# Placement of the FFN input prefetch into reused SBUF at the hand-over from the last attention pass to the FFN

A Trainium2 kernel in raw Bass for eight cores, reviewed for correctness before it was run.

## The reference

~~~python
import jax, jax.numpy as jnp
from jax import lax
import numpy as np
D_MODEL = 2048
BATCH = 4
SEQ = 4096
DEPTH = 1
HEAD_DIM = 64
ATTN_WIDTH = D_MODEL // 2
CONV_WIDTH_CH = D_MODEL - ATTN_WIDTH
N_Q_HEADS = ATTN_WIDTH // HEAD_DIM
N_KV_HEADS = 4
GROUP = N_Q_HEADS // N_KV_HEADS
KV_WIDTH = N_KV_HEADS * HEAD_DIM
N_CONV_GROUPS = CONV_WIDTH_CH // HEAD_DIM
CONV_WIDTH = 3
WINDOW = 128
ROT_DIM = HEAD_DIM // 4
ROPE_THETA = 500000.0
D_FF = ((8 * D_MODEL // 3 + 255) // 256) * 256
IN_WIDTH = ATTN_WIDTH + 2 * KV_WIDTH + 3 * CONV_WIDTH_CH
SPLITS = [ATTN_WIDTH,
          ATTN_WIDTH + KV_WIDTH,
          ATTN_WIDTH + 2 * KV_WIDTH,
          ATTN_WIDTH + 2 * KV_WIDTH + CONV_WIDTH_CH,
          ATTN_WIDTH + 2 * KV_WIDTH + 2 * CONV_WIDTH_CH]
ATTN_SCALE = HEAD_DIM ** -0.5
DEEPNORM_ALPHA = (2 * DEPTH) ** 0.25
DEEPNORM_BETA = (8 * DEPTH) ** -0.25
LN_EPS = 1e-5
RMS_EPS = 1e-6
kernel_name = "hymba_conv_swa_sink_deepnorm_layer"
def _layer_norm(x, g, b):
    xf = x.astype(jnp.float32)
    mu = jnp.mean(xf, axis=-1, keepdims=True)
    var = jnp.mean(jnp.square(xf - mu), axis=-1, keepdims=True)
    y = (xf - mu) * lax.rsqrt(var + LN_EPS)
    return (y * g.astype(jnp.float32) + b.astype(jnp.float32)).astype(x.dtype)
def _rms_norm(x, g):
    xf = x.astype(jnp.float32)
    y = xf * lax.rsqrt(jnp.mean(jnp.square(xf), axis=-1, keepdims=True) + RMS_EPS)
    return (y * g.astype(jnp.float32)).astype(x.dtype)
def _partial_rope(t, positions):
    inv_freq = ROPE_THETA ** (-jnp.arange(0, ROT_DIM, 2, dtype=jnp.float32) / ROT_DIM)
    ang = positions.astype(jnp.float32)[..., None] * inv_freq
    cos = jnp.cos(ang)[:, :, None, :]
    sin = jnp.sin(ang)[:, :, None, :]
    tr = t[..., :ROT_DIM].astype(jnp.float32)
    t1, t2 = tr[..., :ROT_DIM // 2], tr[..., ROT_DIM // 2:]
    rot = jnp.concatenate([t1 * cos - t2 * sin, t2 * cos + t1 * sin], axis=-1).astype(t.dtype)
    return jnp.concatenate([rot, t[..., ROT_DIM:]], axis=-1)
def _sliding_window_attention(q, k, v, sinks):
    b, s = q.shape[0], q.shape[1]
    nb = s // WINDOW
    qb = q.reshape(b, nb, WINDOW, N_KV_HEADS, GROUP, HEAD_DIM)
    kb = k.reshape(b, nb, WINDOW, N_KV_HEADS, HEAD_DIM)
    vb = v.reshape(b, nb, WINDOW, N_KV_HEADS, HEAD_DIM)
    def with_prev(t):
        prev = jnp.concatenate([jnp.zeros_like(t[:, :1]), t[:, :-1]], axis=1)
        return jnp.concatenate([prev, t], axis=2)
    kk, vv = with_prev(kb), with_prev(vb)
    scores = jnp.einsum('bnqhgd,bnkhd->bnhgqk', qb, kk,
                        preferred_element_type=jnp.float32) * ATTN_SCALE
    qi = jnp.arange(WINDOW)[:, None]
    kj = jnp.arange(2 * WINDOW)[None, :]
    rel = qi + WINDOW - kj
    band = (rel >= 0) & (rel < WINDOW)
    first_block = (jnp.arange(nb) == 0)[:, None, None]
    valid = band[None] & ~(first_block & (kj < WINDOW)[None])
    scores = jnp.where(valid[None, :, None, None], scores, -jnp.inf)
    sink_col = jnp.broadcast_to(
        sinks.astype(jnp.float32).reshape(N_KV_HEADS, GROUP)[None, None, :, :, None, None],
        scores.shape[:-1] + (1,))
    probs = jax.nn.softmax(jnp.concatenate([scores, sink_col], axis=-1), axis=-1)[..., :-1]
    out = jnp.einsum('bnhgqk,bnkhd->bnqhgd', probs.astype(v.dtype), vv)
    return out.reshape(b, s, N_Q_HEADS * HEAD_DIM)
def _short_gated_conv(c_gate, b_gate, u, conv_w):
    z = c_gate * u
    s = z.shape[1]
    zp = jnp.pad(z, ((0, 0), (CONV_WIDTH - 1, 0), (0, 0)))
    y = conv_w[0] * zp[:, 0:s] + conv_w[1] * zp[:, 1:s + 1] + conv_w[2] * zp[:, 2:s + 2]
    return b_gate * y
def setup_inputs(seed: int = 0) -> dict:
    key = jax.random.key(seed)
    ks = jax.random.split(key, 16)
    f32 = jnp.float32
    x = jax.random.normal(ks[0], (BATCH, SEQ, D_MODEL), f32)
    offset = jax.random.randint(ks[1], (BATCH, 1), 0, 1024, dtype=jnp.int32)
    positions = (offset + jnp.arange(SEQ, dtype=jnp.int32)[None, :]).astype(jnp.int32)
    w_in = jax.random.normal(ks[2], (DEPTH, D_MODEL, IN_WIDTH), f32) * D_MODEL ** -0.5
    conv_w = jax.random.normal(ks[3], (DEPTH, CONV_WIDTH, CONV_WIDTH_CH), f32) * CONV_WIDTH ** -0.5
    sinks = jax.random.normal(ks[4], (DEPTH, N_Q_HEADS), f32) * 0.5
    g_attn = 1.0 + 0.02 * jax.random.normal(ks[5], (DEPTH, ATTN_WIDTH), f32)
    g_conv = 1.0 + 0.02 * jax.random.normal(ks[6], (DEPTH, CONV_WIDTH_CH), f32)
    w_out = jax.random.normal(ks[7], (DEPTH, D_MODEL, D_MODEL), f32) * (DEEPNORM_BETA * D_MODEL ** -0.5)
    ln1_g = 1.0 + 0.02 * jax.random.normal(ks[8], (DEPTH, D_MODEL), f32)
    ln1_b = 0.02 * jax.random.normal(ks[9], (DEPTH, D_MODEL), f32)
    w_gate = jax.random.normal(ks[10], (DEPTH, D_MODEL, D_FF), f32) * D_MODEL ** -0.5
    w_up = jax.random.normal(ks[11], (DEPTH, D_MODEL, D_FF), f32) * D_MODEL ** -0.5
    w_down = jax.random.normal(ks[12], (DEPTH, D_FF, D_MODEL), f32) * (DEEPNORM_BETA * D_FF ** -0.5)
    ln2_g = 1.0 + 0.02 * jax.random.normal(ks[13], (DEPTH, D_MODEL), f32)
    ln2_b = 0.02 * jax.random.normal(ks[14], (DEPTH, D_MODEL), f32)
    return {"x": x, "positions": positions, "w_in": w_in, "conv_w": conv_w,
            "sinks": sinks, "g_attn": g_attn, "g_conv": g_conv, "w_out": w_out,
            "ln1_g": ln1_g, "ln1_b": ln1_b, "w_gate": w_gate, "w_up": w_up,
            "w_down": w_down, "ln2_g": ln2_g, "ln2_b": ln2_b}
def reference(x, positions, w_in, conv_w, sinks, g_attn, g_conv, w_out,
              ln1_g, ln1_b, w_gate, w_up, w_down, ln2_g, ln2_b):
    b, s, _ = x.shape
    h = x
    for l in range(DEPTH):
        proj = h @ w_in[l]
        q, k, v, c_gate, b_gate, u = jnp.split(proj, SPLITS, axis=-1)
        q = _partial_rope(q.reshape(b, s, N_Q_HEADS, HEAD_DIM), positions)
        k = _partial_rope(k.reshape(b, s, N_KV_HEADS, HEAD_DIM), positions)
        v = v.reshape(b, s, N_KV_HEADS, HEAD_DIM)
        attn = _sliding_window_attention(q, k, v, sinks[l])
        conv = _short_gated_conv(c_gate, b_gate, u, conv_w[l])
        mixed = jnp.concatenate([_rms_norm(attn, g_attn[l]), _rms_norm(conv, g_conv[l])], axis=-1)
        mix_out = mixed @ w_out[l]
        h = _layer_norm(DEEPNORM_ALPHA * h + mix_out, ln1_g[l], ln1_b[l])
        ffn = (jax.nn.silu(h @ w_gate[l]) * (h @ w_up[l])) @ w_down[l]
        h = _layer_norm(DEEPNORM_ALPHA * h + ffn, ln2_g[l], ln2_b[l])
    return h
~~~

## The kernel before

This version read memory that it had not written, or went out of bounds:

~~~text
RuntimeError: Attempt to read data for sbuf tensor ob1_102 (id: 66) accessed memory that's potentially conflicting with
  - h1T_123 (line 169, 
~~~

~~~python
import numpy as np
import ml_dtypes
import concourse.bass as bass
import concourse.mybir as mybir
from concourse.bass_utils import run_bass_kernel_spmd
F32 = mybir.dt.float32
BF16 = mybir.dt.bfloat16
I32 = mybir.dt.int32
U8 = mybir.dt.uint8
ALU = mybir.AluOpType
AF = mybir.ActivationFunctionType
AX = mybir.AxisListType
D = 2048
DFF = 5632
NTILE = 17
TOK = NTILE * 128
ALPHA = 2.0 ** 0.25
ATTN_SCALE = 0.125
LN_EPS = 1e-5
RMS_EPS = 1e-6
TWO_PI = 6.283185307179586
C1 = 6.28125
C2 = float(np.float32(TWO_PI - C1))
C3 = float(np.float32(TWO_PI - C1 - C2))
NWS = 3
GRAN = 256
def _dsize(dt):
    return {F32: 4, BF16: 2, I32: 4, U8: 1}[dt]
class Op:
    __slots__ = ("eng", "fn", "r", "w", "dma", "inc", "seq")
    def __init__(self, eng, fn, r, w, dma):
        self.eng, self.fn, self.r, self.w, self.dma = eng, fn, r, w, dma
        self.inc = False
        self.seq = 0
class Prog:
    def __init__(self, nc):
        self.nc = nc
        self.ops = []
        self.E = {"pe": nc.tensor, "act": nc.scalar, "dve": nc.vector, "pool": nc.gpsimd, "sp": nc.sync}
    def add(self, eng, fn, r=(), w=(), dma=None):
        rk, wk = {}, {}
        for x in r:
            for k in (x.res if isinstance(x, View) else (x,)):
                rk[k] = True
                if isinstance(k, tuple) and k[0] == "ps":
                    wk[k] = True
        for x in w:
            for k in (x.res if isinstance(x, View) else (x,)):
                wk[k] = True
        self.ops.append(Op(eng, fn, tuple(rk), tuple(wk), dma))
    def emit(self, final_wait_eng="sp"):
        nc, ops = self.nc, self.ops
        n = len(ops)
        last_w, rd_eng, rd_dma = {}, {}, {}
        need = [None] * n
        for i, op in enumerate(ops):
            d = {}
            for k in op.r:
                j = last_w.get(k)
                if j is not None:
                    d[j] = True
            for k in op.w:
                j = last_w.get(k)
                if j is not None:
                    d[j] = True
                for j in rd_eng.get(k, {}).values():
                    d[j] = True
                for j in rd_dma.get(k, ()):
                    d[j] = True
            d.pop(i, None)
            for k in op.r:
                if op.dma is not None:
                    rd_dma.setdefault(k, []).append(i)
                else:
                    rd_eng.setdefault(k, {})[op.eng] = i
            for k in op.w:
                last_w[k] = i
                rd_eng[k] = {}
                rd_dma[k] = []
            lst = []
            for j in d:
                pj = ops[j]
                if pj.dma is None and pj.eng == op.eng and op.eng == "pe":
                    continue
                lst.append(j)
                if pj.dma is None:
                    pj.inc = True
            need[i] = lst
        cnt = {}
        for op in ops:
            if op.dma is not None:
                key = ("dma", op.dma)
                cnt[key] = cnt.get(key, 0) + 16
                op.seq = cnt[key]
            elif op.inc:
                cnt[op.eng] = cnt.get(op.eng, 0) + 1
                op.seq = cnt[op.eng]
        for k, v in cnt.items():
            assert v < 32000, (k, v)
        sems = {}
        def sem_of(op):
            key = ("dma", op.dma) if op.dma is not None else op.eng
            if key not in sems:
                sems[key] = nc.alloc_semaphore(f"s{len(sems)}")
            return sems[key]
        waited = {e: {} for e in self.E}
        nwait = 0
        for i, op in enumerate(ops):
            e = self.E[op.eng]
            wl = {}
            for j in need[i]:
                pj = ops[j]
                s = sem_of(pj)
                if pj.seq > wl.get(s, 0):
                    wl[s] = pj.seq
            for s, v in wl.items():
                if waited[op.eng].get(s, 0) < v:
                    e.wait_ge(s, v)
                    waited[op.eng][s] = v
                    nwait += 1
            ins = op.fn(e)
            if op.dma is not None:
                ins.then_inc(sem_of(op), 16)
            elif op.inc:
                ins.then_inc(sem_of(op), 1)
        fe = self.E[final_wait_eng]
        for key, v in cnt.items():
            if isinstance(key, tuple) and key[0] == "dma":
                fe.wait_ge(sems[key], v)
        self.stats = dict(n_ops=n, n_wait=nwait, n_sems=len(sems))
class View:
    __slots__ = ("ap", "res")
    def __init__(self, ap, res):
        self.ap, self.res = ap, res
def build():
    nc = bass.Bass("TRN2", target_bir_lowering=False)
    pr = Prog(nc)
    def din(name, shape, dt):
        return nc.dram_tensor(name, list(shape), dt, kind="ExternalInput")
    x_c = din("x_c", [TOK, D], F32)
    xT_c = din("xT_c", [NTILE, 128, 2048], F32)
    pos_c = din("pos_c", [128, NTILE], I32)
    w_qkv = din("w_qkv", [3, 128, 8192], F32)
    w_cbu = din("w_cbu", [8, 128, 6144], F32)
    w_out = din("w_out", [4, 128, 8192], F32)
    w_gu = din("w_gu", [22, 128, 8192], F32)
    w_down = din("w_down", [4, 4, 128, 5632], F32)
    cf_d = din("cf", [128, 64], F32)
    gattn_d = din("gattn", [1, 1024], F32)
    ln1g_d = din("ln1g", [1, D], F32)
    ln1b_d = din("ln1b", [1, D], F32)
    ln2g_d = din("ln2g", [1, D], F32)
    ln2b_d = din("ln2b", [1, D], F32)
    ident_d = din("ident", [128, 128], BF16)
    mask_d = din("masks", [128, 512], BF16)
    out_c = nc.dram_tensor("out_c", [2048, D], F32, kind="ExternalOutput")
    h1_d = nc.dram_tensor("h1_scr", [2048, D], F32, kind="Internal")
    h1T_d = nc.dram_tensor("h1T_scr", [4, 128, 8192], BF16, kind="Internal")
    total = int(nc.sbuf_bytes_remaining) - 64
    slab = nc.alloc_sbuf_tensor("slab", [128, total], U8)
    base = int(nc.lookup_mloc(slab).addr)
    addr = {}
    class Region:
        def __init__(self, lo, hi):
            self.o, self.hi = lo, hi
        def sb(self, name, free, dt):
            al = GRAN if free * _dsize(dt) >= 1024 else 32
            self.o = (self.o + al - 1) // al * al
            h = nc.alloc_sbuf_tensor_at(name, [128, free], dt, offset=base + self.o)
            addr[id(h)] = (self.o, _dsize(dt))
            self.o += free * _dsize(dt)
            assert self.o <= self.hi, (name, self.o, self.hi)
            return h
    R = Region(0, total)
    ident = R.sb("ident", 128, BF16)
    small = R.sb("small", 224, F32)
    wsl = [R.sb(f"w{i}", 8192, BF16) for i in range(NWS)]
    body = R.o
    A = Region(body, total)
    KT = A.sb("KT", 2 * 640, BF16)
    Vt = A.sb("Vt", 5 * 260, BF16)
    xT = A.sb("xT", 4 * 2048, BF16)
    ktok = [A.sb(f"ktok{i}", 256, BF16) for i in range(4)]
    rope_lo = (A.o + GRAN - 1) // GRAN * GRAN
    A.o = rope_lo
    ropeA = [A.sb(f"ropeA{i}", 128, F32) for i in range(2)]
    ropeB = [A.sb(f"ropeB{i}", 128, F32) for i in range(2)]
    gattn = A.sb("gattn", 1024, F32)
    masks = A.sb("masks", 512, BF16)
    cosT = A.sb("cosT", NTILE * 8, F32)
    snT = A.sb("snT", NTILE * 16, F32)
    zh = A.sb("zh", 16, F32)
    xhz = A.sb("xhz", 32, BF16)
    expsink = A.sb("expsink", 16, F32)
    A.o = max(A.o, body + 4 * 8192)
    wsl.append(A.sb("w3", 8192, BF16))
    qtok = [A.sb(f"qtok{i}", 1024, BF16) for i in range(4)]
    qT = A.sb("qT", 8 * 512, BF16)
    mT = A.sb("mT", 16 * 512, BF16)
    ones = A.sb("ones", 128, BF16)
    cf = A.sb("cf", 64, F32)
    junk = A.sb("junk", 512, BF16)
    lngb = A.sb("lngb", 2 * 2048, F32)
    xpA = A.sb("xpA", 2048, F32)
    at_ = lambda t: Region(addr[id(t)][0], total)
    xpQ = at_(qtok[0]).sb("xpQ", 2048, F32)
    assert addr[id(qtok[3])][0] == addr[id(qtok[0])][0] + 3 * 2048
    xpT = at_(qT).sb("xpT", 2048, F32)
    h1Ts = at_(mT).sb("h1Ts", 16 * 512, BF16)
    s_lo = A.o
    rows = [A.sb(f"rows{i}", 2048, F32) for i in range(4)]
    b_lo = A.o
    h1b = [A.sb(f"h1b{i}", 2048, BF16) for i in range(2)]
    xpB = at_(h1b[0]).sb("xpB", 2048, F32)
    S = Region(s_lo, b_lo)
    atok = [S.sb(f"atok{i}", 1024, F32) for i in range(2)]
    pT = [S.sb(f"pT{i}", 1024, BF16) for i in range(4)]
    mtok = [S.sb(f"mtok{i}", 1024, BF16) for i in range(2)]
    zc = [S.sb(f"zc{i}", 514, F32) for i in range(2)]
    sq = [S.sb(f"sq{i}", 512, BF16) for i in range(2)]
    rstd_c = S.sb("rstd_c", 512, F32)
    obuf = [S.sb("ob0", 512, F32), Region(rope_lo, rope_lo + 2048).sb("ob1", 512, F32)]
    S = Region(b_lo, total)
    usb = [S.sb(f"usb{i}", 512, F32) for i in range(2)]
    ybuf = [S.sb(f"y{i}", 512, F32) for i in range(2)]
    obuf += [S.sb(f"ob{i}", 512, F32) for i in range(2, 8)]
    s_hi = S.o
    xTh = Region(s_hi - 4096, s_hi).sb("xTh", 2048, BF16)
    P0 = Region(s_lo, b_lo)
    posi = P0.sb("posi", NTILE, I32)
    posf = P0.sb("posf", NTILE, F32)
    NA = NTILE * 8
    alo, ang, kf, rr, rc, mm_ = [P0.sb(n, NA, F32) for n in ("alo", "ang", "kf", "rr", "rc", "mm_")]
    ki = P0.sb("ki", NA, I32)
    F = Region(body, total)
    h1T = F.sb("h1T", 2 * 8192, BF16)
    assert F.o <= addr[id(wsl[3])][0]
    sg = F.sb("sg", 512, F32)
    actT = F.sb("actT", 22 * 1024, BF16)
    lngb2 = F.sb("lngb2", 2 * 2048, F32)
    rows2 = [F.sb(f"rowsf{i}", 2048, F32) for i in range(8)]
    ps = nc.alloc_psum_tensor("ps", [128, 8 * 512], F32)
    psb = ps.bitcast(BF16)
    psid = {id(ps): 4, id(psb): 2}
    cache = {}
    def V(t, off, dims, p0=0, npart=128):
        dims = [list(x) for x in dims]
        key = (id(t), off, tuple(map(tuple, dims)))
        res = cache.get(key)
        if res is None:
            starts = [off]
            for st, c in dims[:-1]:
                starts = [s + st * i for s in starts for i in range(c)]
            st, c = dims[-1]
            lo_, hi_ = min(0, st * (c - 1)), max(0, st * (c - 1))
            out = {}
            if id(t) in psid:
                z = psid[id(t)]
                for s in starts:
                    for b in range((s + lo_) * z // 2048, (s + hi_) * z // 2048 + 1):
                        out[("ps", b)] = True
            else:
                a0, z = addr[id(t)]
                for s in starts:
                    for g in range((a0 + (s + lo_) * z) // GRAN, (a0 + (s + hi_ + 1) * z - 1) // GRAN + 1):
                        out[g] = True
            res = cache[key] = tuple(out)
        Fr = t.shape[1]
        return View(bass.AP(t, p0 * Fr + off, [[Fr, npart]] + dims), res)
    def DAP(t, off, dims):
        return bass.AP(t, off, [list(x) for x in dims])
    def PS(b, off=0, n=512):
        return V(ps, b * 512 + off, [[1, n]])
    def sm(o, n=1):
        return V(small, o, [[1, n]])
    def mm(out, lhsT, rhs, start, stop):
        pr.add("pe", lambda e: e.matmul(out.ap, lhsT=lhsT.ap, rhs=rhs.ap, start=start, stop=stop), r=[lhsT, rhs], w=[out])
    def transpose(out, in_):
        idv = V(ident, 0, [[1, 128]])
        pr.add("pe", lambda e: e.transpose(out=out.ap, in_=in_.ap, identity=idv.ap), r=[in_, idv], w=[out])
    def act(out, in_, func, scale=1.0, bias=None, accum=None):
        kw = {}
        r, w = [in_], [out]
        if isinstance(scale, View):
            r.append(scale)
            kw["scale"] = scale.ap
        elif scale != 1.0:
            kw["scale"] = scale
        if bias is not None:
            r.append(bias)
            kw["bias"] = bias.ap
        if accum is not None:
            w.append(accum)
            kw["accum_out"] = accum.ap
        pr.add("act", lambda e: e.activation(out=out.ap, in_=in_.ap, func=func, **kw), r=r, w=w)
    def acopy(out, in_):
        pr.add("act", lambda e: e.copy(out=out.ap, in_=in_.ap), r=[in_], w=[out])
    def tt(out, in0, in1, op):
        pr.add("dve", lambda e: e.tensor_tensor(out=out.ap, in0=in0.ap, in1=in1.ap, op=op), r=[in0, in1], w=[out])
    def ts(out, in0, s1, s2, op0, op1=None):
        r = [in0] + [s for s in (s1, s2) if isinstance(s, View)]
        g = lambda s: s.ap if isinstance(s, View) else s
        if op1 is None:
            pr.add("dve", lambda e: e.tensor_scalar(out=out.ap, in0=in0.ap, scalar1=g(s1), scalar2=None, op0=op0), r=r, w=[out])
        else:
            pr.add("dve", lambda e: e.tensor_scalar(out=out.ap, in0=in0.ap, scalar1=g(s1), scalar2=g(s2), op0=op0, op1=op1), r=r, w=[out])
    def stt(out, in0, s, in1, op0, op1, accum=None):
        r = [in0, in1] + ([s] if isinstance(s, View) else [])
        w = [out] + ([accum] if accum is not None else [])
        sv = s.ap if isinstance(s, View) else s
        kw = {"accum_out": accum.ap} if accum is not None else {}
        pr.add("dve", lambda e: e.scalar_tensor_tensor(out=out.ap, in0=in0.ap, scalar=sv, in1=in1.ap, op0=op0, op1=op1, **kw), r=r, w=w)
    def dcopy(out, in_):
        pr.add("dve", lambda e: e.tensor_copy(out=out.ap, in_=in_.ap), r=[in_], w=[out])
    def memset(out, val):
        pr.add("dve", lambda e: e.memset(out.ap, val), w=[out])
    def load(eng, out, src, key, r=()):
        pr.add(eng, lambda e: e.dma_start(out=out.ap, in_=src), r=r, w=[out], dma=key)
    def store(dst, in_, key, w=()):
        pr.add("sp", lambda e: e.dma_start(out=dst, in_=in_.ap), r=[in_], w=w, dma=key)
    sm_next = [0]
    def smalloc(n=1):
        o = sm_next[0]
        sm_next[0] += n
        assert sm_next[0] <= 224
        return o
    ab_seq = [(w_, i) for p in range(4) for w_, n in (("qkv", 3), ("cbu", 8), ("out", 4)) for i in ((2, 0, 1) if w_ == "qkv" else range(n))]
    ab_n = [0, 0]
    def ab_load():
        i = ab_n[0]
        ab_n[0] += 1
        if i >= len(ab_seq):
            return
        w_, k = ab_seq[i]
        src = {"qkv": w_qkv, "cbu": w_cbu, "out": w_out}[w_][k, :, :]
        n = 6144 if w_ == "cbu" else 8192
        s = i % 4
        parts = 4 if i == 0 else (1 if w_ == "cbu" else 2)
        for h in range(parts):
            m = n // parts
            load("pool", V(wsl[s], h * m, [[1, m]]), src[:, h * m:(h + 1) * m], ("w", s, h))
    def ab_take():
        i = ab_n[1]
        ab_n[1] += 1
        return i % 4
    ws_i = [0]
    def wload(src, n):
        s = ws_i[0] % NWS
        ws_i[0] += 1
        load("pool", V(wsl[s], 0, [[1, n]]), src, ("w", s, 0))
        return s
    def xload(tile):
        if tile == 0:
            load("pool", V(xTh, 0, [[1, 2048]]), xT_c[0, :, :], ("xTh",))
        else:
            i = (tile - 1) % 4
            load("pool", V(xT, i * 2048, [[1, 2048]]), xT_c[tile, :, :], ("xT", i))
    full = lambda t, n: V(t, 0, [[1, n]])
    load("sp", full(posi, NTILE), pos_c.ap(), ("c", "posi"))
    load("sp", full(cf, 64), cf_d.ap(), ("c", "cf"))
    load("sp", full(ident, 128), ident_d.ap(), ("c", "ident"))
    load("sp", full(masks, 512), mask_d.ap(), ("c", "masks"))
    xload(0)
    ab_load()
    for t_ in range(1, 5):
        xload(t_)
    for _ in range(3):
        ab_load()
    memset(full(ones, 128), 1.0)
    memset(V(Vt, 64, [[65, 20]]), 1.0)
    EPS_RMS, EPS_LN = sm(smalloc()), sm(smalloc())
    memset(EPS_RMS, RMS_EPS)
    memset(EPS_LN, LN_EPS)
    a1 = lambda t: full(t, NA)
    dcopy(full(posf, NTILE), full(posi, NTILE))
    bcp = V(posf, 0, [[1, NTILE], [0, 8]])
    tt(V(ang, 0, [[8, NTILE], [1, 8]]), bcp, V(cf, 0, [[0, NTILE], [1, 8]]), ALU.mult)
    tt(V(alo, 0, [[8, NTILE], [1, 8]]), bcp, V(cf, 8, [[0, NTILE], [1, 8]]), ALU.mult)
    ts(a1(kf), a1(ang), 1.0 / TWO_PI, None, ALU.mult)
    dcopy(a1(ki), a1(kf))
    dcopy(a1(kf), a1(ki))
    stt(a1(rr), a1(kf), -C1, a1(ang), ALU.mult, ALU.add)
    stt(a1(rr), a1(kf), -C2, a1(rr), ALU.mult, ALU.add)
    stt(a1(rr), a1(kf), -C3, a1(rr), ALU.mult, ALU.add)
    tt(a1(rr), a1(rr), a1(alo), ALU.add)
    def wrap(t):
        ts(a1(mm_), a1(t), float(np.pi), -TWO_PI, ALU.is_gt, ALU.mult)
        tt(a1(t), a1(t), a1(mm_), ALU.add)
        ts(a1(mm_), a1(t), -float(np.pi), TWO_PI, ALU.is_lt, ALU.mult)
        tt(a1(t), a1(t), a1(mm_), ALU.add)
        ts(a1(t), a1(t), 3.1415925, -3.1415925, ALU.min, ALU.max)
    wrap(rr)
    ts(a1(rc), a1(rr), float(np.pi / 2), None, ALU.add)
    wrap(rc)
    sin_hi = V(snT, 8, [[16, NTILE], [1, 8]])
    act(sin_hi, V(rr, 0, [[8, NTILE], [1, 8]]), AF.Sin)
    act(a1(cosT), a1(rc), AF.Sin)
    pr.add("act", lambda e: e.mul(out=V(snT, 0, [[16, NTILE], [1, 8]]).ap, in_=sin_hi.ap, mul=-1.0), r=[sin_hi], w=[V(snT, 0, [[16, NTILE], [1, 8]])])
    act(full(expsink, 16), V(cf, 48, [[1, 16]]), AF.Exp)
    def ln_stats(o):
        def s1():
            pr.add("dve", lambda e: e.tensor_reduce(out=V(small, o + 8, [[1, 2]]).ap, in_=V(small, o, [[4, 2], [1, 4]]).ap, op=ALU.add, axis=AX.X), r=[sm(o, 8)], w=[sm(o + 8, 2)])
            ts(sm(o + 10), sm(o + 8), -1.0 / D, None, ALU.mult)
            tt(sm(o + 11), sm(o + 10), sm(o + 10), ALU.mult)
            stt(sm(o + 11), sm(o + 9), 1.0 / D, sm(o + 11), ALU.mult, ALU.subtract)
            act(sm(o + 12), sm(o + 11), AF.Ln, bias=EPS_LN)
            act(sm(o + 13), sm(o + 12), AF.Exp, scale=-0.5)
        return s1
    def ln_apply(row, o, gb, half=None):
        lo, n = (0, 2048) if half is None else (half * 1024, 1024)
        def s2():
            rv = V(row, lo, [[1, n]])
            stt(rv, rv, sm(o + 10), V(gb, lo, [[1, n]]), ALU.add, ALU.mult)
            stt(rv, rv, sm(o + 13), V(gb, 2048 + lo, [[1, n]]), ALU.mult, ALU.add)
        return s2
    ln1_o = [smalloc(14) for _ in range(4)]
    att_o = smalloc(2 * 8 + 4 * 3)
    def ln1_tail(p, t, banks):
        hb = h1b[t % 2]
        def cast():
            store(h1_d[(4 * p + t) * 128:(4 * p + t + 1) * 128, :], full(rows[t], 2048), ("h1", t), w=[("dh1", 4 * p + t)])
            acopy(full(hb, 2048), full(rows[t], 2048))
        def tr():
            b0, b1 = (nb8(), nb8()) if p == 3 else banks
            for c in range(16):
                b = b0 if c < 8 else b1
                transpose(V(psb, b * 1024 + (c % 8) * 128, [[1, 128]]), V(hb, c * 128, [[1, 128]]))
            acopy(V(h1Ts, t * 128, [[512, 8], [1, 128]]), V(psb, b0 * 1024, [[128, 8], [1, 128]]))
            dcopy(V(h1Ts, 8 * 512 + t * 128, [[512, 8], [1, 128]]), V(psb, b1 * 1024, [[128, 8], [1, 128]]))
            if t == 3:
                store(h1T_d[p, :, :], full(h1Ts, 8192), ("h1Ts",), w=[("dh1T", p)])
        return cast, tr
    bank = [0]
    def nb8():
        b = bank[0] % 8
        bank[0] += 1
        return b
    def h1T_load(b_):
        for th in range(2):
            load("sp", V(h1T, th * 8192, [[1, 8192]]), h1T_d[2 * b_ + th, :, :], ("h1T", th), r=[("dh1T", 2 * b_ + th)])
    bg = {}
    def run_bg(point):
        for f in bg.pop(point, ()):
            f()
    wq = {}
    for p in range(4):
        tiles = ([0] if p == 0 else []) + [1 + 4 * p + i for i in range(4)]
        rot = [4, 5, 6, 7]
        ri = [0]
        def nb():
            b = rot[ri[0] % 4]
            ri[0] += 1
            return b
        def xcol(tile, c):
            if tile == 0:
                return V(xTh, c * 128, [[1, 128]])
            return V(xT, ((tile - 1) % 4) * 2048 + c * 128, [[1, 128]])
        def rope(b, tile, nh, dst, dst_dims, i):
            if nh == 8:
                hd = [[64, 8]]
                bc = lambda t_, o_, inner: V(t_, o_, [[0, 8]] + inner)
                tmp = lambda t_: V(t_, 0, [[16, 8], [1, 16]])
                tmp3 = lambda t_: V(t_, 0, [[16, 8], [8, 2], [1, 8]])
            else:
                hd = [[64, 4]]
                bc = lambda t_, o_, inner: V(t_, o_, [[0, 4]] + inner)
                tmp = lambda t_: V(t_, 0, [[16, 4], [1, 16]])
                tmp3 = lambda t_: V(t_, 0, [[16, 4], [8, 2], [1, 8]])
            tt(tmp3(ropeA[i]), V(ps, b * 512, hd + [[8, 2], [1, 8]]), bc(cosT, tile * 8, [[0, 2], [1, 8]]), ALU.mult)
            tt(tmp3(ropeB[i]), V(ps, b * 512 + 8, hd + [[-8, 2], [1, 8]]), bc(snT, tile * 16, [[8, 2], [1, 8]]), ALU.mult)
            tt(V(dst[0], dst[1], dst_dims), tmp(ropeA[i]) if nh == 8 else V(ropeA[i], 0, [[32, 2], [16, 2], [1, 16]]),
               tmp(ropeB[i]) if nh == 8 else V(ropeB[i], 0, [[32, 2], [16, 2], [1, 16]]), ALU.add)
        def qkv_group(cg, tile):
            s = wq[cg]
            b = nb()
            for c in range(16):
                mm(PS(b), xcol(tile, c), V(wsl[s], c * 512, [[1, 512]]), c == 0, c == 15)
            i = (tile + cg) % 2
            tl = (tile - 1) % 4
            if cg < 2:
                q = qtok[tl]
                acopy(V(q, cg * 64 + 16, [[128, 8], [1, 48]]), V(ps, b * 512 + 16, [[64, 8], [1, 48]]))
                rope(b, tile, 8, (q, cg * 64), [[128, 8], [1, 16]], i)
            else:
                kt = ktok[tl]
                acopy(V(kt, 16, [[64, 2], [128, 2], [1, 48]]), V(ps, b * 512 + 16, [[128, 2], [64, 2], [1, 48]]))
                acopy(V(Vt, tile % 5 * 260, [[65, 4], [1, 64]]), V(ps, b * 512 + 256, [[64, 4], [1, 64]]))
                rope(b, tile, 4, (kt, 0), [[64, 2], [128, 2], [1, 16]], i)
        def k_tr(tile):
            tl = (tile - 1) % 4
            b = nb()
            for c in range(2):
                transpose(V(psb, b * 1024 + c * 128, [[1, 128]]), V(ktok[tl], c * 128, [[1, 128]]))
            dcopy(V(KT, tile % 5 * 128, [[640, 2], [1, 128]]), V(psb, b * 1024, [[128, 2], [1, 128]]))
        def q_tr(tile):
            tl = (tile - 1) % 4
            b = nb()
            for j in range(8):
                transpose(V(psb, b * 1024 + j * 128, [[1, 128]]), V(qtok[tl], j * 128, [[1, 128]]))
            acopy(V(qT, tl * 128, [[512, 8], [1, 128]]), V(psb, b * 1024, [[128, 8], [1, 128]]))
        def att_scores(a):
            t, c = a // 2, a % 2
            gp = 4 * p + t
            mko = 256 if (p == 0 and t == 0) else 0
            for ci, tile in ((0, gp), (1, gp + 1)):
                for kk in range(2):
                    mm(PS(2 * kk + ci), V(KT, c * 640 + tile % 5 * 128, [[1, 128]], p0=64 * kk, npart=64),
                       V(qT, 4 * c * 512 + t * 128, [[512, 4], [1, 128]], p0=64 * kk, npart=64), True, True)
            for kk in range(2):
                buf = pT[(2 * a + kk) % 4]
                act(full(buf, 1024), V(ps, 2 * kk * 512, [[1, 1024]]), AF.Exp, scale=ATTN_SCALE)
                pr_v = V(buf, 0, [[512, 2], [128, 4], [1, 128]])
                tt(pr_v, pr_v, V(masks, mko, [[128, 2], [0, 4], [1, 128]]), ALU.mult)
        def att_pv(a):
            t, c = a // 2, a % 2
            gp = 4 * p + t
            for kk in range(2):
                kv = c + 2 * kk
                buf = pT[(2 * a + kk) % 4]
                for g in range(4):
                    for ci, tile in ((0, gp), (1, gp + 1)):
                        mm(PS(2 * kk, g * 65, 65), V(buf, ci * 512 + g * 128, [[1, 128]]), V(Vt, tile % 5 * 260 + kv * 65, [[1, 65]]), ci == 0, ci == 1)
            at = atok[t % 2]
            so = att_o + 16 + (t % 4) * 3
            for kk in range(2):
                kv = c + 2 * kk
                do = att_o + 8 * kk
                tt(sm(do, 4), V(ps, 2 * kk * 512 + 64, [[65, 4]]), V(expsink, 4 * kv, [[1, 4]]), ALU.add)
                pr.add("dve", lambda e, do=do: e.reciprocal(out=sm(do + 4, 4).ap, in_=sm(do, 4).ap), r=[sm(do, 4)], w=[sm(do + 4, 4)])
                tt(V(at, kv * 256, [[64, 4], [1, 64]]), V(ps, 2 * kk * 512, [[65, 4], [1, 64]]), V(small, do + 4, [[1, 4], [0, 64]]), ALU.mult)
            sqv = V(at, c * 256, [[512, 2], [1, 256]])
            act(V(junk, 0, [[256, 2], [1, 256]]), sqv, AF.Square, accum=sm(so + c))
        def att_norm(t):
            so = att_o + 16 + (t % 4) * 3
            tt(sm(so + 2), sm(so), sm(so + 1), ALU.add)
            act(sm(so + 2), sm(so + 2), AF.Ln, scale=1.0 / 1024.0, bias=EPS_RMS)
            act(sm(so + 2), sm(so + 2), AF.Exp, scale=-0.5)
            stt(full(mtok[t % 2], 1024), full(atok[t % 2], 1024), sm(so + 2), full(gattn, 1024), ALU.mult, ALU.mult)
        def att_mt(t):
            for j in range(8):
                transpose(V(psb, 3 * 1024 + j * 128, [[1, 128]]), V(mtok[t % 2], j * 128, [[1, 128]]))
            acopy(V(mT, t * 128, [[512, 8], [1, 128]]), V(psb, 3 * 1024, [[128, 8], [1, 128]]))
        def conv_mm(s, g, b):
            for c in range(16):
                mm(PS(b), V(wsl[s], c * 384 + g * 128, [[1, 128]]), V(xT, c * 128, [[2048, 4], [1, 128]]), c == 0, c == 15)
        def conv_halo(s):
            for g, off in ((0, 0), (2, 2)):
                for c in range(16):
                    mm(PS(1, off, 2), V(wsl[s], c * 384 + g * 128, [[1, 128]]), V(xhz, c * 2, [[1, 2]]), c == 0, c == 15)
        qn = [0]
        def q_step(cg, tile):
            qkv_group(cg, tile)
            run_bg(qn[0])
            qn[0] += 1
        if p == 0:
            dcopy(V(xhz, 0, [[2, 16], [1, 2]]), V(xTh, 126, [[128, 16], [1, 2]]))
        own = tiles[-4:]
        wq[2] = ab_take()
        for i, tile in enumerate(tiles):
            q_step(2, tile)
            if i >= 2:
                k_tr(tiles[i - 2])
        ab_load()
        wq[0] = ab_take()
        q_step(0, own[0])
        k_tr(own[2])
        q_step(0, own[1])
        k_tr(own[3])
        for tile in own[2:]:
            q_step(0, tile)
        ab_load()
        wq[1] = ab_take()
        q_step(1, own[0])
        q_step(1, own[1])
        q_tr(own[0])
        q_step(1, own[2])
        att_scores(0)
        q_tr(own[1])
        q_step(1, own[3])
        ab_load()
        att_pv(0)
        q_tr(own[2])
        if p == 0:
            behind = [V(wsl[wq[1]], 4096, [[1, 4096]])]
            load("sp", full(gattn, 1024), DAP(gattn_d, 0, [[0, 128], [1, 1024]]), ("c", "gattn"), r=behind)
        def xpl(dt):
            dst, key = ((xpA, 0), (xpQ, 1), (xpT, 2), (xpB, 3))[dt]
            r0 = (1 + 4 * p) * 128
            load("sp", V(dst, 0, [[512, 4], [1, 512]]), DAP(x_c, r0 * D + dt * 512, [[D, 128], [128 * D, 4], [1, 512]]), ("xp", key))
        if p > 0:
            xpl(0)
        BS = 7
        for u in range(8):
            s = ab_take()
            zs = u % 2
            a = u + 1
            if 0 < u < 7:
                att_scores(a)
            conv_mm(s, 0, 4)
            if u == 0:
                att_scores(a)
                q_tr_late = own[3]
                b_save = rot
                tl = (q_tr_late - 1) % 4
                for j in range(8):
                    transpose(V(psb, 7 * 1024 + j * 128, [[1, 128]]), V(qtok[tl], j * 128, [[1, 128]]))
                acopy(V(qT, tl * 128, [[512, 8], [1, 128]]), V(psb, 7 * 1024, [[128, 8], [1, 128]]))
            conv_mm(s, 2, 5)
            if p == 0:
                conv_halo(s)
            acopy(full(usb[zs], 512), PS(5))
            if p == 0:
                o_uh = att_o
                uh = V(rstd_c, 2 * u, [[1, 2]])
                acopy(uh, PS(1, 2, 2))
                tt(V(zc[zs], 0, [[1, 2]]), PS(1, 0, 2), uh, ALU.mult)
            else:
                dcopy(V(zc[zs], 0, [[1, 2]]), V(zh, 2 * u, [[1, 2]]))
            if u == 1:
                xpl(1)
            elif u == 3 and p == 0:
                load("sp", V(lngb, 0, [[1, 2048]]), DAP(ln1g_d, 0, [[0, 128], [1, D]]), ("lng", 0))
                load("sp", V(lngb, 2048, [[1, 2048]]), DAP(ln1b_d, 0, [[0, 128], [1, D]]), ("lng", 1))
                xpl(0)
            elif u == 7:
                xpl(2)
            if a < 8:
                att_pv(a)
            if u in (1, 3, 5, 7):
                att_mt(u // 2)
            if u >= 1:
                mm(PS(BS), full(ones, 128), full(sq[(u - 1) % 2], 512), u == 1, False)
            tt(V(zc[zs], 2, [[1, 512]]), PS(4), full(usb[zs], 512), ALU.mult)
            act(full(ybuf[zs], 512), V(zc[zs], 2, [[1, 512]]), AF.Copy, scale=V(cf, 16 + 3 * u + 2, [[1, 1]]))
            dcopy(V(zh, 2 * u, [[1, 2]]), V(zc[zs], 512, [[1, 2]]))
            stt(full(ybuf[zs], 512), V(zc[zs], 1, [[1, 512]]), V(cf, 16 + 3 * u + 1, [[1, 1]]), full(ybuf[zs], 512), ALU.mult, ALU.add)
            stt(full(ybuf[zs], 512), V(zc[zs], 0, [[1, 512]]), V(cf, 16 + 3 * u, [[1, 1]]), full(ybuf[zs], 512), ALU.mult, ALU.add)
            if a < 8 and a % 2 == 1:
                att_norm(a // 2)
            conv_mm(s, 1, 6)
            ab_load()
            ob = full(obuf[u], 512)
            tt(ob, PS(6), full(ybuf[zs], 512), ALU.mult)
            act(full(sq[zs], 512), ob, AF.Square)
        if p < 3:
            for i in range(4):
                xload(1 + 4 * (p + 1) + i)
        else:
            h1T_load(0)
        xpl(3)
        wo = [ab_take() for _ in range(4)]
        def og(dt, t, b, lo):
            for c in range(8 * lo, 8 * lo + 8):
                mm(PS(b), V(mT, c * 512 + t * 128, [[1, 128]]), V(wsl[wo[dt]], c * 512, [[1, 512]]), c == 0, c == 15)
        order = [(dt, t) for dt in range(4) for t in range(4)]
        lead = {}
        for k in range(5):
            lead[k] = k
            og(order[k][0], order[k][1], k, 0)
            if k == 0:
                mm(PS(BS), full(ones, 128), full(sq[1], 512), False, True)
        act(full(rstd_c, 512), PS(BS), AF.Ln, scale=1.0 / 1024.0, bias=EPS_RMS)
        act(full(rstd_c, 512), full(rstd_c, 512), AF.Exp, scale=-0.5)
        for j in range(8):
            stt(V(mT, (8 + j) * 512, [[1, 512]]), full(obuf[j], 512), V(cf, 40 + j, [[1, 1]]), full(rstd_c, 512), ALU.mult, ALU.mult)
        def o_evac(k, b):
            dt, t = order[k]
            o = ln1_o[t]
            rv = V(rows[t], dt * 512, [[1, 512]])
            stt(rv, V((xpA, xpQ, xpT, xpB)[dt], t * 512, [[1, 512]]), ALPHA, PS(b), ALU.mult, ALU.add, accum=sm(o + dt))
            act(full(junk, 512), rv, AF.Square, accum=sm(o + 4 + dt))
        bseq = [5, 6, 7, 0, 1, 2, 3, 4]
        for k, (dt, t) in enumerate(order):
            if k < 5:
                b = k
            else:
                b = bseq[(k - 5) % 8]
                og(dt, t, b, 0)
            og(dt, t, b, 1)
            if t == 3:
                ab_load()
            o_evac(k, b)
            if k >= 13:
                ln_stats(ln1_o[k - 13])()
        ln_stats(ln1_o[3])()
        bg = {}
        for t in range(4):
            cast, tr = ln1_tail(p, t, ((0, 1), (2, 3))[t % 2])
            bg.setdefault(2 * t, []).append(ln_apply(rows[t], ln1_o[t], lngb, 0))
            bg.setdefault(2 * t + 1, []).extend([ln_apply(rows[t], ln1_o[t], lngb, 1), cast])
            bg.setdefault(2 * t + 4, []).append(tr)
    ln2_o = [smalloc(14) for _ in range(8)]
    load_seq = []
    for b_ in range(2):
        for hf in range(2):
            load_seq += [("gu", hf * 11 + i) for i in range(11)]
            load_seq += [("dn", hf * 2 + pc, dt) for dt in range(3 if b_ + hf == 2 else 4) for pc in range(2)]
    lpos = [0]
    slot_of = {}
    def ensure(n):
        while lpos[0] < min(n, len(load_seq)):
            k = load_seq[lpos[0]]
            if k[0] == "gu":
                slot_of[lpos[0]] = wload(w_gu[k[1], :, :], 8192)
            else:
                slot_of[lpos[0]] = wload(w_down[k[1], k[2], :, :], 5632)
            lpos[0] += 1
    use = [0]
    def take():
        i = use[0]
        use[0] += 1
        ensure(i + NWS)
        return slot_of[i]
    todo = []
    gn = [0]
    def ln2_half(t, h):
        ln_apply(rows2[t], ln2_o[t], lngb2, h)()
        store(out_c[(8 + t) * 128:(9 + t) * 128, h * 1024:(h + 1) * 1024], V(rows2[t], h * 1024, [[1, 1024]]), ("outh", t, h))
    def ln2_full(b_, t):
        def f1():
            ln_stats(ln2_o[t])()
            ln_apply(rows2[t], ln2_o[t], lngb2)()
            r0 = (8 * b_ + t) * 128
            store(out_c[r0:r0 + 128, :], full(rows2[t], 2048), ("out", t))
        return f1
    def rows_load(b_, t):
        r0 = (8 * b_ + t) * 128
        load("sp", full(rows2[t], 2048), h1_d[r0:r0 + 128, :], ("rows2", t), r=[("dh1", 8 * b_ + t)])
    for b_ in range(2):
        for hf in range(2):
            for fp in range(11):
                s = take()
                for i in range(2):
                    f = 2 * fp + i
                    for th in range(2):
                        bg_, bu_ = nb8(), nb8()
                        for gi, bb in ((0, bg_), (1, bu_)):
                            for c in range(16):
                                mm(PS(bb), V(wsl[s], c * 512 + gi * 256 + i * 128, [[1, 128]]), V(h1T, th * 8192 + c * 512, [[1, 512]]), c == 0, c == 15)
                        act(full(sg, 512), PS(bg_), AF.Silu)
                        tt(V(actT, f * 1024 + th * 512, [[1, 512]]), PS(bu_), full(sg, 512), ALU.mult)
                        if b_ == 0 and hf == 0:
                            run_bg(gn[0])
                        gn[0] += 1
                    if b_ == 0 and hf == 0 and f == 4:
                        load("sp", V(lngb2, 0, [[1, 2048]]), DAP(ln2g_d, 0, [[0, 128], [1, D]]), ("lng2", 0))
                        load("sp", V(lngb2, 2048, [[1, 2048]]), DAP(ln2b_d, 0, [[0, 128], [1, D]]), ("lng2", 1))
                        for t in range(8):
                            rows_load(0, t)
                    if b_ == 1 and hf == 0 and f >= 1 and todo:
                        t = todo.pop(0)
                        ln2_full(0, t)()
                        if t >= 2:
                            rows_load(1, t - 2)
                        if t == 7:
                            rows_load(1, 6)
                            rows_load(1, 7)
            if hf == 1 and b_ == 0:
                h1T_load(1)
            final = b_ == 1 and hf == 1
            def dn(b, w, w0, pc, t):
                for k in range(11):
                    mm(PS(b), V(actT, (pc * 11 + k) * 1024 + t * 128, [[1, 128]]), V(w, w0 + k * 512, [[1, 512]]), pc == 0 and k == 0, pc == 1 and k == 10)
            def d_evac(b, dt, t):
                rv = V(rows2[t], dt * 512, [[1, 512]])
                if hf == 0:
                    stt(rv, rv, ALPHA, PS(b), ALU.mult, ALU.add)
                else:
                    stt(rv, rv, 1.0, PS(b), ALU.mult, ALU.add, accum=sm(ln2_o[t] + dt))
                    act(full(sg, 512), rv, AF.Square, accum=sm(ln2_o[t] + 4 + dt))
            for dt in range(2 if final else 4):
                bks = [nb8() for _ in range(8)]
                for pc in range(2):
                    s = take()
                    for t in range(8):
                        dn(bks[t], wsl[s], 0, pc, t)
                        if pc == 1:
                            d_evac(bks[t], dt, t)
                if final and dt == 0:
                    for pc in range(2):
                        load("pool", V(h1T, pc * 8192, [[1, 5632]]), w_down[2 + pc, 3, :, :], ("wl", pc))
            if final:
                s0, s1 = take(), take()
                for t in range(8):
                    for dt, ws_ in ((2, ((wsl[s0], 0), (wsl[s1], 0))), (3, ((h1T, 0), (h1T, 8192)))):
                        b = nb8()
                        for pc in range(2):
                            dn(b, ws_[pc][0], ws_[pc][1], pc, t)
                        d_evac(b, dt, t)
                        if dt == 2 and t > 0:
                            ln_stats(ln2_o[t - 1])()
                            ln2_half(t - 1, 0)
                            ln2_half(t - 1, 1)
                ln_stats(ln2_o[7])()
                ln2_half(7, 0)
                ln2_half(7, 1)
            if hf == 1 and b_ == 0:
                todo = list(range(8))
    pr.emit()
    return nc, pr
def _host_consts():
    bf = ml_dtypes.bfloat16
    ident = np.eye(128, dtype=np.float32).astype(bf)
    k = np.arange(128)[:, None]
    q = np.arange(128)[None, :]
    maskp = (k > q).astype(np.float32).astype(bf)
    maskc = (k <= q).astype(np.float32).astype(bf)
    inv64 = 500000.0 ** (-np.arange(0, 16, 2, dtype=np.float64) / 16.0)
    hi = inv64.astype(np.float32)
    lo = (inv64 - hi.astype(np.float64)).astype(np.float32)
    invf = np.broadcast_to(np.concatenate([hi, lo])[None, :], (128, 16)).copy()
    return ident, maskp, maskc, invf
_CACHE = {}
def make_in_maps(x, positions, w_in, conv_w, sinks, g_attn, g_conv, w_out, ln1_g, ln1_b, w_gate, w_up, w_down, ln2_g, ln2_b, cores=range(8)):
    ident, maskp, maskc, invf = _host_consts()
    f = lambda a: np.ascontiguousarray(np.asarray(a, dtype=np.float32))
    x = np.asarray(x)
    positions = np.asarray(positions)
    wi = np.asarray(w_in[0], np.float32)
    qkv = f(wi[:, :1536].reshape(16, 128, 3, 512).transpose(2, 1, 0, 3)).reshape(3, 128, 8192)
    cbu = f(wi[:, 1536:].reshape(16, 128, 3, 8, 128).transpose(3, 1, 0, 2, 4)).reshape(8, 128, 6144)
    wo = f(np.asarray(w_out[0]).reshape(16, 128, 4, 512).transpose(2, 1, 0, 3)).reshape(4, 128, 8192)
    gu = np.stack([np.asarray(w_gate[0]).reshape(16, 128, 22, 256), np.asarray(w_up[0]).reshape(16, 128, 22, 256)], axis=0)
    gu = f(gu.transpose(3, 2, 1, 0, 4)).reshape(22, 128, 8192)
    wd = f(np.asarray(w_down[0]).reshape(4, 11, 128, 4, 512).transpose(0, 3, 2, 1, 4)).reshape(4, 4, 128, 5632)
    shared = {
        "w_qkv": qkv, "w_cbu": cbu, "w_out": wo, "w_gu": gu, "w_down": wd,
        "cf": f(np.concatenate([invf, np.asarray(conv_w[0], np.float32).reshape(3, 8, 128).transpose(2, 1, 0).reshape(128, 24),
                                np.asarray(g_conv[0], np.float32).reshape(8, 128).T,
                                np.broadcast_to(np.asarray(sinks[0], np.float32)[None, :], (128, 16))], axis=1)),
        "gattn": f(g_attn[0]).reshape(1, 1024),
        "ln1g": f(ln1_g[0]).reshape(1, D), "ln1b": f(ln1_b[0]).reshape(1, D), "ln2g": f(ln2_g[0]).reshape(1, D), "ln2b": f(ln2_b[0]).reshape(1, D),
        "ident": ident,
    }
    maps = []
    for core in cores:
        b, half = core // 2, core % 2
        s0 = half * 2048
        xc = np.zeros((TOK, D), np.float32)
        pc = np.zeros((TOK,), np.int32)
        xc[128:] = x[b, s0:s0 + 2048]
        pc[128:] = positions[b, s0:s0 + 2048]
        if half == 1:
            xc[:128] = x[b, s0 - 128:s0]
            pc[:128] = positions[b, s0 - 128:s0]
        m = dict(shared)
        m["x_c"] = xc
        m["xT_c"] = np.ascontiguousarray(xc.reshape(NTILE, 128, 16, 128).transpose(0, 3, 2, 1)).reshape(NTILE, 128, 2048)
        m["pos_c"] = np.ascontiguousarray(pc.reshape(NTILE, 128).T)
        m["masks"] = np.concatenate([maskp, maskc, maskp if half == 1 else np.zeros_like(maskp), maskc], axis=1)
        maps.append(m)
    return maps
def kernel(**inputs):
    if "nc" not in _CACHE:
        _CACHE["nc"] = build()[0]
    nc = _CACHE["nc"]
    maps = make_in_maps(**inputs)
    res = run_bass_kernel_spmd(nc, maps, core_ids=list(range(8)))
    out = np.empty((4, 4096, D), np.float32)
    for core in range(8):
        b, half = core // 2, core % 2
        out[b, half * 2048:(half + 1) * 2048] = np.asarray(res.results[core]["out_c"])
    return out
~~~

## The change

The FFN input `h1T` shares SBUF with buffers of the attention phase, among them `ob1`, one of the eight conv outputs. The change moves `h1T_load(0)` for the last pass from just after the conv loop to just after the loop that normalises `obuf[0..7]` into `mT`. The prefetch then starts once the last reader of `ob1` is in the program, and it still overlaps most of the output projection.

~~~diff
--- before.py
+++ after.py
@@ -644,10 +644,8 @@
             act(full(sq[zs], 512), ob, AF.Square)
         if p < 3:
             for i in range(4):
                 xload(1 + 4 * (p + 1) + i)
-        else:
-            h1T_load(0)
         xpl(3)
         wo = [ab_take() for _ in range(4)]
         def og(dt, t, b, lo):
             for c in range(8 * lo, 8 * lo + 8):
@@ -662,8 +660,10 @@
         act(full(rstd_c, 512), PS(BS), AF.Ln, scale=1.0 / 1024.0, bias=EPS_RMS)
         act(full(rstd_c, 512), full(rstd_c, 512), AF.Exp, scale=-0.5)
         for j in range(8):
             stt(V(mT, (8 + j) * 512, [[1, 512]]), full(obuf[j], 512), V(cf, 40 + j, [[1, 1]]), full(rstd_c, 512), ALU.mult, ALU.mult)
+        if p == 3:
+            h1T_load(0)
         def o_evac(k, b):
             dt, t = order[k]
             o = ln1_o[t]
             rv = V(rows[t], dt * 512, [[1, 512]])
~~~

## The check

The check is the build for the chip, then a run in the instruction-level simulator with its race detector on. The run must end, and the outputs must be finite and agree with the reference within bounds. The ways it can end:

A. it passes
B. a data race: two accesses to the same memory (SBUF, PSUM or DRAM) that nothing orders, a PSUM bank conflict among them
C. a semaphore race: a wait that different increments can meet, or an increment or clear that is not ordered with a wait and can change what the wait sees
D. deadlock or hang: instructions wait on each other for ever, whether the build finds the cycle, the simulator stops, or the run times out
E. NaN or inf turns up in an output or on the way
F. wrong values: finite, but they differ from the reference by more than the check allows
G. a read of memory that was never written or still holds another tile's data, or an access out of bounds
H. the build refuses the kernel: no space, an operand or instruction that the hardware rules do not allow, or a check of the builder such as low-precision accumulation
I. the chip stops the program with an error

## The review, before the run

Offsets below are bytes from `body`, which is 50432 and a multiple of 256.

**The moved load.** `h1T` covers 0..32768. `ob1` is at `rope_lo` = 23808..25856, inside it. Its last reader is the `stt(V(mT, (8 + j) * 512, ...), full(obuf[j], 512), ...)` loop, which now precedes the load.
- Other tenants of that range are KT, Vt, xT, ktok, rope, gattn, masks, cosT and most of snT. All have their last use in the QKV, attention or conv code before this point.
- `w3` starts at 33024, so the output projection's fourth weight slot is clear of `h1T`.
- The DRAM sources `dh1T` 0 and 1 are stored during passes 1 and 2, and the load names them in `r=`.
- The reported fault is closed.

**Semaphores and ordering.** `emit` takes RAW, WAR and WAW from 256-byte granules and skips only PE-on-PE. Each wait points to an earlier op, so there is no cycle. DMA keys are per slot, and reuse of a slot is serialised by WAW or WAR. The moved load on `sp` waits for a DVE op that needs nothing later on `sp`.

**Other aliases in the attention passes.**
- `xpB` (141056..149248) ends where `ob2` begins. It replaces usb and ybuf after their last use.
- `rows` replaces atok, pT, sq, rstd_c and ob0 only after the normalisation loop.
- The earlier run reached the last pass, which supports these.

**Tail of pass 3 inside the FFN: the least trusted place.** The last pass has no following QKV phase, so its `bg` work runs in the first FFN half through `run_bg(gn[0])`, with `gn` advancing once per `th`.
- `bg.setdefault(2 * t + 4, []).append(tr)` puts `tr` for t=3 at point 10.
- f=4 runs points 8 and 9, so point 10 belongs to f=5.
- The block `if b_ == 0 and hf == 0 and f == 4:` follows the `th` loop of f=4. It issues the `lngb2` loads and all eight `rows_load(0, t)` before point 10.

Addresses in the FFN region:
- `sg` ends at 34816, `actT` at 79872, and `lngb2` is 79872..96256.
- `rows2[t]` starts at 96256 + 8192·t, so `rows2[5]` is 137216..145408 and `rows2[6]` is 145408..153600.

Addresses in the attention region:
- `mT`/`h1Ts` is 65792..82176.
- `h1b[0]` starts at 141056, and `h1b[1]` is 145152..149248.

`tr` for t=3 reads `h1b[1]`, written by `cast` at point 7. By point 10, `rows2[5]` has replaced its first 256 bytes and `rows2[6]` the rest. The granule tracker does not prevent this. It makes the transposes wait for those loads, so the stale order is guaranteed. The first transpose (c=0) reads exactly the 256 bytes now owned by `rows2[5]`. The simulator refuses such a read, as it refused `ob1` against `h1T`.

A second collision follows. `lngb2` overwrites 79872..82176 of `h1Ts`, which holds finished columns of tiles 0..2 for c=14 and 15. `store(h1T_d[p, :, :], full(h1Ts, 8192), ...)` at t=3 then reads those bytes, and t=3's evacuation writes into `lngb2`. If neither read were refused, tokens 1536..2047 of each core would be wrong.

The earlier run stopped on `ob1` before reaching this code, so it says nothing about it. Issuing the block after f=5 would clear it: `tr` is then traced first and the loads wait on it.

**Rest of the FFN.** `actT` reaches `h1Ts` only at f=15. `take` and `ensure` reuse a weight slot only after its previous user is traced. The `h1T` reload for `b_ == 1` follows the last gate/up use. `rows2` ends at 161792, and the unchanged layout already built. Numerics are untouched.

Chances: A 4%, B 2%, C 1%, D 1%, E 1%, F 4%, G 85%, H 1%, I 1%.

Forecast: G.

## The result

The version produced NaN or inf.

~~~text
NonfiniteError: ps has 247 nan elements, 0.188446044921875%
~~~

## The repair

A later version passed the same check. Against the failing version:

~~~diff
--- before.py
+++ after.py
@@ -742,7 +742,7 @@
                         if b_ == 0 and hf == 0:
                             run_bg(gn[0])
                         gn[0] += 1
-                    if b_ == 0 and hf == 0 and f == 4:
+                    if b_ == 0 and hf == 0 and f == 6:
                         load("sp", V(lngb2, 0, [[1, 2048]]), DAP(ln2g_d, 0, [[0, 128], [1, D]]), ("lng2", 0))
                         load("sp", V(lngb2, 2048, [[1, 2048]]), DAP(ln2b_d, 0, [[0, 128], [1, D]]), ("lng2", 1))
                         for t in range(8):
~~~

## Why

The evidence points to tile 3's transposes in the last pass, which read `h1b[1]` after the FFN had loaded fp32 rows over it.

**Code order.** In pass 3 the `bg` work runs in the first FFN half. `cast` for t=3 goes to point 2·3+1 = 7. `bg.setdefault(2 * t + 4, []).append(tr)` puts its `tr` at point 10. `gn` advances once per `th`, so f=4 runs points 8 and 9, and f=5 runs point 10. The block `if b_ == 0 and hf == 0 and f == 4:` stands after f=4's `th` loop. Both `lngb2` loads and all eight `rows_load(0, t)` are therefore added between point 9 and point 10.

**Addresses, in bytes from `body`.**
- `h1b[1]` is 145152..149248.
- `rows2[5]` is 137216..145408 and `rows2[6]` is 145408..153600. Together they cover all of `h1b[1]`.

`emit` sees shared granules, so the loads wait for the earlier users of those bytes, and the later transposes wait for the loads. The waits enforce the wrong order. `transpose(V(psb, ...), V(hb, c * 128, ...))` then reads fp32 rows of `h1_d` as bf16.

**The count.** 247 elements at 0.188446044921875 % give 131072 = 128 × 1024 elements. This is the size of `V(psb, b0 * 1024, [[128, 8], [1, 128]])`, one bank as the evacuations in `tr` read it. Half of those bf16 elements, 65536, are the low halves of fp32 values. A bf16 is NaN for 254 of 65536 bit patterns. If the low halves are about uniform, some 254 NaN are expected, and 247 fits a bank filled wholly from fp32 rows.

**A second overlap in the same block.** `lngb2` is 79872..96256, and `h1Ts` is 65792..82176.
- The load replaces finished `h1Ts` columns of tiles 0..2 for c=14 and 15, which the later store to `h1T_d` would send out.
- Tile 3's evacuations for c=13, 14 and 15 would write three 256-byte pieces into the ln2 gains: columns 0..63, 256..319 and 512..575.

**The repair.** Its one line changes `f == 4` to `f == 6`. The loads are now added after points 12 and 13, so `tr` and its store at point 10 come first in code order. The granule tracker then makes the loads wait for them. This cures both overlaps: no address changes, and the last reader now precedes the overwrite. The repaired version passed.

The move of `h1T_load(0)` behind the normalisation loop has nothing to do with the NaN. It answers the earlier `ob1` refusal, which is no longer the first error, and the repair keeps it.

**Not settled.**
- Whether the `acopy` of `b0` or the `dcopy` of `b1` raised the message. Both banks were filled from overwritten bytes.
- Why the simulator refused `ob1` under `h1T`, but by its message let the read of `h1b[1]` through until the values proved non-finite.
- Whether `f == 5` would do. By the code it should: not run.

## On a chip

By the code it would do harm on a chip: the semaphore waits themselves place the row loads before the transposes, so tile 3's `h1T` columns would be built from fp32 bytes, NaN among them, and parts of the ln2 gains would be overwritten for every token of the core. The Trainium skill's DMA page says that a full completion increment means the data has landed, so the overwritten bytes would be there when the transposes read them. No chip run is shown.

## The review in hindsight

The review named the cause, the `f == 4` block before `tr` at point 10, with the right addresses, but forecast G and gave E 1 %.

The step that went wrong is "The simulator refuses such a read, as it refused `ob1` against `h1T`." One refusal was carried over to another pair of buffers as if certain. The code shown cannot decide whether that check fires.

What the code could decide is what the bytes would do if read: all of `h1b[1]` would hold fp32 rows taken as bf16. If the low halves are about uniform, some 254 in 65536 of them are NaN patterns, so a bank filled from them holds some NaN almost surely. The review stopped at "tokens 1536..2047 of each core would be wrong" and left F above E. With the refusal in doubt, E was the natural second choice.

That sentence also understates the damage. The review noted that tile 3's evacuation writes into `lngb2`, but did not follow it to the ln2 gains, which every token uses.

Its suggested cure, issuing the block later, is the kind of repair that passed, with f=6 in place of f=5.

## What to carry to other kernels

When two phases share memory by hand-placed offsets and the first phase's tail is deferred into the second, list each deferred reader with its trip and compare it with every load that reuses its bytes. A tracker that derives waits from code order orders a misplaced load faithfully and does not protect the bytes that a later-added reader still needs. Work out as well what the overwritten bytes mean in the reader's dtype: fp32 data with about uniform low halves, read as bf16, gives NaN at a countable rate, and dividing a reported count by its percentage gives the size of the access that was checked. A checker that refused one stale read need not refuse the next.
